# A change to a kernel

A Trainium2 kernel in raw Bass. Each change is traced through the code before it is run; then its result is given, and at the end why.

## The inputs

From the reference program:

~~~python
D_MODEL = 1024
BATCH = 1
SEQ = 256
DEPTH = 2
HEAD_DIM = 64
ROT_DIM = HEAD_DIM // 4
ROPE_THETA = 500000.0
NORM_EPS = 1e-6
Q_BLOCK = 128
D_FF = 2816
NEG_INF = -1e30
A_GROUPS = 4
A_CHUNK = 128
A_WIDTH = A_GROUPS * HEAD_DIM
B_HEADS = 12
B_KV_HEADS = 3
B_WIDTH = B_HEADS * HEAD_DIM
B_KV_WIDTH = B_KV_HEADS * HEAD_DIM
CMP_LEN = 32
CMP_STRIDE = 16
CMP_HIDDEN = 256
SLC_BLOCK = 64
SLC_TOPN = 8
WINDOW = 512
N_BRANCH = 3
FORCE_SCORE = 1e4
C_HEADS = 8
C_WIDTH = C_HEADS * HEAD_DIM
IDX_HEADS = 4
IDX_DIM = 32
IDX_ROT = IDX_DIM // 4
DSA_TOPK = 256
D_HEADS = 8
D_WIDTH = D_HEADS * HEAD_DIM
MOBA_BLOCK = 256
MOBA_TOPK = 3
EVEN_SPLITS = (2 * A_WIDTH, B_WIDTH) + (B_KV_WIDTH,) * 6 + (B_HEADS * N_BRANCH,)
ODD_SPLITS = (C_WIDTH, HEAD_DIM, HEAD_DIM, IDX_HEADS * IDX_DIM, IDX_DIM, IDX_HEADS, D_WIDTH, D_WIDTH, D_WIDTH)
EVEN_IN = sum(EVEN_SPLITS)
ODD_IN = sum(ODD_SPLITS)
MIX_OUT = A_WIDTH + B_WIDTH
N_EVEN = (DEPTH + 1) // 2
N_ODD = DEPTH // 2
DEPTH_2 = 1
def setup_inputs(seed=0):
    out = dict(first_inputs(seed))
    for name, value in second_inputs(seed + 1).items():
        if name != "x":
            out[name + "_2"] = value
    return out
def setup_inputs(seed=0):
    import zlib
    import numpy as np
    out = dict(_drawn_inputs(seed))
    spreads = {}
    factors = {'ev_cmp_pos_k': 4.312,
     'g_mix_2': 3.409,
     'w1_2': 3.445,
     'w2_2': 3.109,
     'a0_2': 3.999,
     'k_k_2': 62.1,
     'k_a_2': 2.902,
     'lnx_g_2': 58.16,
     'lnx_b_2': 40.218,
     'b_rgate_2': 34.49,
     'b_igate_2': 18.587,
     'g_ffn_2': 2.749,
     'b_rg_2': 6.04,
     'b_re_2': 27.786,
     'g_final_2': 28.014,
     'conv_b_2': 7.695,
     'b_ada_f_2': 3.105}
    for name, (base, spread) in spreads.items():
        noise = np.random.default_rng([zlib.crc32(name.encode()), seed]).standard_normal(out[name].shape)
        drawn = base * np.exp(spread * noise) if base else spread * noise
        out[name] = jnp.asarray(drawn.astype(out[name].dtype))
    for name, factor in factors.items():
        out[name] = (out[name] * factor).astype(out[name].dtype)
    return out
~~~

## The kernel

This version passes the check below. Parts that the changes do not touch are left out, as marked.

~~~python
from contextlib import ExitStack
import numpy as np
import concourse.bass as bass
from concourse import mybir
ALU = mybir.AluOpType
ACT = mybir.ActivationFunctionType
F32 = mybir.dt.float32
F32R = mybir.dt.float32r
I32 = mybir.dt.int32
U32 = mybir.dt.uint32
AX = mybir.AxisListType
P = 128
T = 256
D = 1024
NEG = -1e30
RING = 4
SLOT = 2048
# ... lines 18 to 24 stand in the diff
def slot_order():
    o = []
    ada = [0]
    def units(tag, n):
        for u in range(n):
# ... lines 30 to 55 left out
    ("sgu_b", 4),
    ("sgu_wT", 512), ("sgu_n", 256), ("w2k", 128), ("w2v", 128), ("pos_k", 16), ("pos_v", 16),
    ("lw1", 512), ("la1", 512), ("lg1", 1024), ("lw2", 512), ("la2", 512), ("lg2", 512),
    ("wr", 512), ("wi", 512), ("wre", 288), ("bre", 36),
# ... lines 60 to 66 stand in the diff
    for n, w in spec:
        out[n] = (at, w)
        at += w
    return out, at
COFF, NCOL = offsets(COLS)
KOFF, NCON = offsets(CONSTS)
def const_array():
    a = np.zeros((P, NCON), np.float32)
    def put(n, v):
        o, w = KOFF[n]
        a[:v.shape[0], o:o + w] = v.reshape(v.shape[0], w)
    i = np.arange(P)
    put("ident", np.eye(P))
    put("ones", np.ones((P, P)))
    put("bones", (i[:, None] // 64 == i[None, :] // 64) * 1.0)
    put("triT", (i[:, None] <= i[None, :]) * 1.0)
    tri = np.where(i[None, :] <= i[:, None], 0.0, NEG)
    put("madd0", tri)
    put("madd1", np.concatenate([np.zeros((P, P)), tri], 1))
    t = i[:, None, None] + 128 * np.arange(2)[None, :, None]
    ok = (np.arange(15)[None, None, :] * 16 + 31) <= t
    put("cm01", ok * 1.0)
# ... lines 89 to 95 stand in the diff
        lo = (i[:, None] // (2 * m) == i[None, :] // (2 * m)) & (i[:, None] // m % 2 == 1) & (i[None, :] // m % 2 == 0)
        put(f"lv{n}", lo * 1.0)
        put(f"lt{n}", lo.T * 1.0)
    return a
# ... lines 100 to 102 left out
    def wait_ge(self, sem, value):
        if self.seen.get(id(sem), 0) < value:
            self.seen[id(sem)] = value
            self.eng.wait_ge(sem, value)
    def up(self, sem):
        self.count[id(sem)] = self.count.get(id(sem), 0) + 1
        self.last = (sem, self.count[id(sem)])
        return sem, 1
    def own(self):
        if self.last is not None:
            self.wait_ge(*self.last)
# ... lines 114 to 121 left out
    place, before, user, cyc = [], [], {}, 0
# ... lines 123 to 132 left out
def build(nc, W, S, K, XI, POS, OUT):
    with ExitStack() as ctx:
        def sb(name, shape, dt=F32):
            return ctx.enter_context(nc.sbuf_tensor(name, shape, dt))
        def signals(names):
            return [ctx.enter_context(nc.semaphore(n)) for n in names.split()]
# ... lines 139 to 143 left out
        with ExitStack() as c2:
            c2.enter_context(nc.sbuf_tensor("CGAP", [P, COFF["sgu_wT"][0]], F32))
# ... lines 146 to 148 left out
            c2.enter_context(nc.sbuf_tensor("KGAP", [P, NCOL + KOFF["madd0"][0] - COFF["sgu_wT"][0] - 4096 - 1024 - 512], F32))
# ... lines 150 to 152 left out
        SQ = sb("SQ", [P, 8, T])
# ... lines 154 to 156 left out
        small = sb("small", [P, 512])
# ... lines 158 to 160 left out
        with ExitStack() as c2:
# ... lines 162 to 166 left out
            c2.enter_context(nc.sbuf_tensor("WGAP", [P, NAR - 8192 - SRING * 4096], F32))
            WH = c2.enter_context(nc.sbuf_tensor("WH", [P, SRING, SLOT], F32R))
            WL = c2.enter_context(nc.sbuf_tensor("WL", [P, SRING, SLOT], F32R))
        with ExitStack() as c2:
            c2.enter_context(nc.sbuf_tensor("OGAP", [P, 5120], F32))
            OH = c2.enter_context(nc.sbuf_tensor("OH", [P, 8, T], F32R))
            OL = c2.enter_context(nc.sbuf_tensor("OL", [P, 8, T], F32R))
        with ExitStack() as c2:
            EH1 = c2.enter_context(nc.sbuf_tensor("EH1", [P, SLOT], F32R))
            EL1 = c2.enter_context(nc.sbuf_tensor("EL1", [P, SLOT], F32R))
            c2.enter_context(nc.sbuf_tensor("EGAP", [P, NAR - SRING * 4096 - 4096], F32))
            XS = c2.enter_context(nc.sbuf_tensor("XS", [P, 4, 2, 1024], F32R))
            EH0, EH2, EL2, EH3, EL3, EL0 = [c2.enter_context(nc.sbuf_tensor(n, [P, SLOT], F32R)) for n in ("EH0", "EH2", "EL2", "EH3", "EL3", "EL0")]
        with ExitStack() as c2:
            c2.enter_context(nc.sbuf_tensor("MGAP", [P, NAR - 640], F32))
            MK = c2.enter_context(nc.sbuf_tensor("MK", [P, 640], F32R))
        EH, EL = (EH0, EH1, EH2, EH3), (EL0, EL1, EL2, EL3)
        ps = ctx.enter_context(nc.psum_tensor("ps", [P, 8, 512], F32))
        d_pos, d_x, d_cons, d_cols, d_mats, d_out = signals("d_pos d_x d_cons d_cols d_mats d_out")
        d_ring = signals("d_ring0 d_ring1 d_ring2 d_ring3")
        (v_own,) = signals("v_own")
# ... lines 188 to 190 left out
        p_gu, a_silu, v_mul, a_ah, v_al, p_dn, p_res, v_x = signals("p_gu a_silu v_mul a_ah v_al p_dn p_res v_x")
        v_ada, p_ada, v_mod, a_tab, v_tab = signals("v_ada p_ada v_mod a_tab v_tab")
        p_pt, v_z, a_z, p_hT, a_hT, v_hT = signals("p_pt v_z a_z p_hT a_hT v_hT")
        a_mk, p_s, v_nm, a_e, p_t, a_pt, v_pt, p_o, v_o, v_fin = signals("a_mk p_s v_nm a_e p_t a_pt v_pt p_o v_o v_fin")
        p_ot, a_oh, v_ol, p_pr = signals("p_ot a_oh v_ol p_pr")
        g_kv, g_ms, p_kt, a_kt, v_kt, a_uv = signals("g_kv g_ms p_kt a_kt v_kt a_uv")
        a_hid, p_hid, p_kc, p_vb = signals("a_hid p_hid p_kc p_vb")
        p_sg, v_sg, a_gate, p_cs, v_cm, a_ce, v_cp = signals("p_sg v_sg a_gate p_cs v_cm a_ce v_cp")
        p_ct, a_ct, p_co, v_co = signals("p_ct a_ct p_co v_co")
        v_rope2, p_ix, v_ix = signals("v_rope2 p_ix v_ix")
        g_xb, p_w2, v_w2, a_w2, v_sh, v_cv = signals("g_xb p_w2 v_w2 a_w2 v_sh v_cv")
# ... lines 202 to 208 stand in the diff
        p_mr, v_mr, a_mr, g_mr = signals("p_mr v_mr a_mr g_mr")
        p_xt, a_xh, v_xl, p_xs, a_xs, v_xs, a_xw = signals("p_xt a_xh v_xl p_xs a_xs v_xs a_xw")
        p_th, v_oa, a_os, v_os = signals("p_th v_oa a_os v_os")
        d_md = signals("d_md0 d_md1")
# ... lines 213 to 216 left out
        def KC(n, a=None, b=None):
            o, w = KOFF[n]
            a, b = (0, w) if a is None else (a, b)
            return cons[:, o + a:o + b]
        ident = KC("ident")
# ... lines 222 to 269 left out
        def act_split(act, q, *ns):
            for n in ns:
                i = split_slots[n]
                for c in range(4):
# ... lines 274 to 277 left out
                    act.activation(hi(n)[:, c * 512:c * 512 + 512], ring[:, i % RING, c * 512:c * 512 + 512], ACT.Copy).then_inc(*q.up(a_wh))
# ... lines 279 to 298 left out
        def act_norm(act, q, tag, x, between=(), nextf=ACT.Silu):
# ... lines 300 to 312 left out
            if tag in SPLIT_NORM:
                for i in range(4):
                    q.wait_ge(v_xn, 4 * NORMED[tag] + i + 1)
                    act.activation(HH[:, 2 * i:2 * i + 2, :], SQ[:, 2 * i:2 * i + 2, :], ACT.Copy).then_inc(*q.up(a_hh))
# ... lines 317 to 350 left out
        def act_two_norms(act, q, x):
# ... lines 352 to 362 left out
            for i in range(4):
                q.wait_ge(v_xn, i + 1)
                act.activation(HH[:, 2 * i:2 * i + 2, :], SQ[:, 2 * i:2 * i + 2, :], ACT.Copy).then_inc(*q.up(a_hh))
# ... lines 366 to 404 left out
        def act_late_norm(act, q, tag, x, gain, before=(), between=(), columns=False):
# ... lines 406 to 431 left out
        def dve_late_norm(v, q, tag, before=(), between=(), columns=False):
# ... lines 433 to 506 left out
        def act_units(act, q, tag, extra=None):
            n, h0, d0 = 11, half0(tag), down0(tag)
            for i in range(2 * n):
# ... lines 510 to 516 left out
                act.activation(AH[:, si, :], AF[:, si, 0, :], ACT.Copy).then_inc(*q.up(a_ah))
# ... lines 518 to 520 left out
        def dve_units(v, q, tag, extra=None):
            n, h0, d0 = 11, half0(tag), down0(tag)
            for i in range(2 * n):
# ... lines 524 to 528 left out
                v.tensor_tensor(AF[:, si], ps[:, b, :].rearrange("p (a t) -> p a t", a=2), RS[:, :].unsqueeze(1).broadcast_to([P, 2, T]), ALU.mult).then_inc(*q.up(v_gu))
# ... lines 530 to 581 left out
        def dve_tables(v, q):
# ... lines 583 to 587 left out
                ins = v.tensor_scalar(ang[:, th * 8:(th + 1) * 8], KC("inv"), posf[:, th:th + 1], None, ALU.mult)
# ... lines 589 to 597 left out
            c2 = float(np.float32(np.round((2 * np.pi - c1) * 2 ** 20) / 2 ** 20))
# ... lines 599 to 1005 left out
        def act_even(act, q):
            copy_heads(act, q, QN, 12, 0, [0, 1], 0)
            act_masks(act, q)
            for w in range(2):
                for h in range(3):
                    i = 3 * w + h
                    q.wait_ge(p_kt, i + 1)
                    act.activation(kct[0:64, w, h, :], ps[0:64, 2 + i % 2, 0:T], ACT.Copy).then_inc(*q.up(a_kt))
# ... lines 1014 to 1027 left out
            for a in range(2):
                q.wait_ge(p_ct, a + 1)
                act.activation(pct[:, a], ps[:, 6 + a, 0:384].rearrange("p (g t) -> p g t", g=3), ACT.Copy).then_inc(*q.up(a_ct))
            act_attention(act, q, even_items, 0, 0, ePT)
        def dve_even(v, q):
# ... lines 1033 to 1065 left out
            v.tensor_tensor(sw, sw, KC("triT").unsqueeze(1).broadcast_to([P, 4, 128]), ALU.mult).then_inc(*q.up(v_ev))
# ... lines 1067 to 1092 left out
            for a in range(2):
# ... lines 1094 to 1102 left out
                v.tensor_tensor(pv, pv, cst[:, 0, a, :].unsqueeze(2).broadcast_to([P, 12, 15]), ALU.subtract).then_inc(*q.up(v_cm))
# ... lines 1104 to 1112 left out
            for a in range(2):
                ov = ps[:, 4:6, :].rearrange("p b (h d) -> p (b h) d", d=64)[:, 0:12, :]
                q.wait_ge(p_co, a + 1)
                v.tensor_tensor(Ob[:, a], ov, cst[:, 1, a, :].unsqueeze(2).broadcast_to([P, 12, 64]), ALU.mult).then_inc(*q.up(v_co))
            def finish(v, q, item, o, r):
# ... lines 1118 to 1120 left out
                v.tensor_tensor(otmp, o, r.unsqueeze(2).broadcast_to([P, 4, 64]), ALU.mult).then_inc(*q.up(v_o))
# ... lines 1122 to 1125 left out
        def pool_even(pool, q):
            z_done(q, 0)
            for a in range(2):
                for w in range(2):
                    src = eZ[:, a, 1664 + 192 * w:1664 + 192 * (w + 1)].rearrange("p (h d) -> p h d", h=3)
                    pool.tensor_copy(kv2[:, a, w], src.unsqueeze(2).broadcast_to([P, 3, 2, 64])).then_inc(*q.up(g_kv))
# ... lines 1132 to 1201 left out
        def dve_odd(v, q):
# ... lines 1203 to 1212 left out
            for th in range(2):
# ... lines 1214 to 1226 left out
                v.tensor_tensor(w_, w_, KC("madd%d" % th), ALU.add).then_inc(*q.up(v_own))
            def topk():
                for th in range(2):
# ... lines 1230 to 1240 left out
                    v.tensor_tensor(ms, w_, KC("madd%d" % th), ALU.add).then_inc(*q.up(v_ix))
                    if th == 1:
                        yield
            def finish(v, q, item, o, r):
                br, th, heads = item[0], item[1], item[2]
                h0 = heads[0] + 8 * br
                v.tensor_tensor(Oh[:, th, h0:h0 + 4, :], o, r.unsqueeze(2).broadcast_to([P, 4, 64]), ALU.mult).then_inc(*q.up(v_o))
            dve_attention(v, q, odd_items, ITEMS0, CHUNKS0, oPT, finish, topk())
        get = carve((4096, RB + 4096))
        RKV = get(12 * T).rearrange("p (c t) -> p c t", c=12)
# ... lines 1251 to 1253 left out
        SG = get(16 * T).rearrange("p (c t) -> p c t", c=16)
        get = carve((0, 4096), (4096 + 36 * T + 12, NAR))
        MG = get(2048).rearrange("p (c t) -> p c t", c=8)
        XX = get(2048).rearrange("p (i t) -> p i t", i=16)
# ... lines 1258 to 1263 left out
        AI = get(4 * T).rearrange("p (c t) -> p c t", c=4)
# ... lines 1265 to 1271 left out
        GXt = GXf.rearrange("p (c j w t) -> p c j w t", c=4, j=2, w=2)
        GM = get(16 * 512).rearrange("p (i n) -> p i n", i=16)
        d4 = SQ[:, 4:8, :]
        CU = SQ[:, 0:4, :]
        PP = xm[:, 4:8, :]
        Rr, Kr, Vr = RKV[:, 0:4, :], RKV[:, 4:8, :], RKV[:, 8:12, :]
        KKn = AR[:, 2048:3072].rearrange("p (c t) -> p c t", c=4)
# ... lines 1279 to 1293 stand in the diff
        def half_bank(b0, c):
# ... lines 1295 to 1300 stand in the diff
                q.wait_ge(v_wl, n + 1)
                if g < 4:
                    q.wait_ge(v_x, 20 + b + 1)
                elif g - 4 < 8:
# ... lines 1305 to 1307 left out
                for j in range(2):
                    for k in range(8):
                        c = slice(k * 256 + j * 128, k * 256 + j * 128 + 128)
                        q.wait_ge(v_hl, 4 * SPLIT_NORM["mix2"] + k // 2 + 1)
                        m = mm3(pe, ps[:, b, j * T:(j + 1) * T], hi(n)[:, c], lo(n)[:, c], HH[:, k, :], HL[:, k, :], k == 0, k == 7)
                m.then_inc(*q.up(p_w2))
        def act_win2(act, q):
            n0 = at[("win2", 0)]
            for g in range(18):
# ... lines 1317 to 1320 left out
                if g >= 8:
                    q.wait_ge(p_w2, g + 1)
                    if g >= 10:
                        q.wait_ge(v_sh, 3)
                        q.wait_ge(v_cv, 2)
                        act.activation(SG[:, c - 20:c - 18, :], pv, ACT.Sigmoid).then_inc(*q.up(a_w2))
                    else:
                        act.activation(GB[:, c - 16:c - 14, :], pv, ACT.Gelu_apprx_tanh).then_inc(*q.up(a_w2))
        def dve_win2(v, q):
            n0 = at[("win2", 0)]
            for g in range(18):
# ... lines 1332 to 1335 left out
                if g < 8:
                    q.wait_ge(p_w2, g + 1)
                    v.tensor_copy(RKV[:, c:c + 2, :] if g < 6 else XB[:, c - 12:c - 10, 3:T + 3], pv).then_inc(*q.up(v_w2))
                if g in (6, 7, 8):
# ... lines 1340 to 1342 left out
                    v.tensor_tensor(SG[:, 12:16, 1:T], X[:, :, 0:T - 1], X[:, :, 1:T], ALU.subtract).then_inc(*q.up(v_own))
                    v.tensor_scalar(SG[:, 12:16, 0:1], X[:, :, 0:1], -1.0, None, ALU.mult).then_inc(*q.up(v_own))
# ... lines 1345 to 1349 left out
                if g in (8, 9):
                    q.wait_ge(g_xb, 1)
                    for i in (2 * g - 16, 2 * g - 15):
                        q.own()
                        v.tensor_scalar(SG[:, 8 + i, :], XB[:, i, 0:T], C("conv_w", 4 * i, 4 * i + 1), C("conv_b", i, i + 1), ALU.mult, ALU.add).then_inc(*q.up(v_own))
# ... lines 1355 to 1374 left out
        def projected(q, tag, n):
            s = ("pb", "pa").index(tag)
            q.wait_ge(*((p_raw, 4 + 2 * s + n // 2 + 1) if n % 2 else (p_pp, 2 * s + n // 2 + 1)))
        def pe_heads_sum(pe, q, src):
            for c in range(4):
                m = pe.matmul(half_bank(4, c), KC("bones"), src[:, c, :], start=True, stop=True)
            m.then_inc(*q.up(p_wk))
        def pe_second(pe, q):
# ... lines 1383 to 1388 left out
            for n, (w1, w2, r, dst, mix) in enumerate(LORAS):
                if n:
                    q.wait_ge(a_l1, n)
                for k in range(8):
                    q.wait_ge(v_mx, 8 * n + k + 1)
# ... lines 1394 to 1403 left out
            pe_heads_sum(pe, q, d4)
            q.wait_ge(v_wk, 4)
            pe_proj_p(pe, q, "pb", GB, 0, lambda b: (a_gr, 2 * b + 2))
            q.wait_ge(v_wk, 6)
# ... lines 1408 to 1448 stand in the diff
                    if n > 1:
                        q.wait_ge(a_n1, 4 * n - 8 + s + 1)
                    for w in range(4):
# ... lines 1452 to 1474 stand in the diff
            def out(h, j):
# ... lines 1476 to 1495 stand in the diff
                m = pe.matmul(ps[r0:r0 + 64, 6, c * 64:c * 64 + 64], TM["b"][:, 0, c, r0:r0 + 64], SA[:, 0, h, :], start=False, stop=True, skip_group_check=True)
# ... lines 1497 to 1503 stand in the diff
            q.wait_ge(v_un, 1)
            for h in range(8):
                r0, c = 64 * (h % 2), h // 2
                m = pe.matmul(ps[:, 1 + h % 2, c * 64:c * 64 + 64], WT[r0:r0 + 64, c, :], UT[r0:r0 + 64, c, :], start=False, stop=True, skip_group_check=True)
            m.then_inc(*q.up(p_sa))
            v_out(1)
            for h in range(8):
                r0, c = 64 * (h % 2), h // 2
                pe.matmul(out(h, 1), GXt[r0:r0 + 64, c, 1, 1, :], UT[r0:r0 + 64, c, :], start=False, stop=False, skip_group_check=True)
# ... lines 1513 to 1519 left out
            q.wait_ge(v_ya, 2)
            pe_proj_p(pe, q, "pa", Y, 4, lambda b: (v_yc, 2))
        def act_second(act, q):
# ... lines 1523 to 1526 left out
            for n, (w1, w2, r, dst, mix) in enumerate(LORAS):
# ... lines 1528 to 1530 left out
                act.activation(lr[0:r, :], ps[0:r, 4, 0:T], (ACT.Tanh, ACT.Copy, ACT.Sigmoid)[n]).then_inc(*q.up(a_l1))
                q.wait_ge(p_l2, n + 1)
                for c in range(4):
                    if n < 2:
                        act.activation(dst[:, c, :], half_bank(5, c), ACT.Sigmoid, bias=C(("w0", "a0")[n], c, c + 1)).then_inc(*q.up(a_l2))
                    else:
                        act.activation(dst[:, c, :], half_bank(5, c), ACT.Copy).then_inc(*q.up(a_l2))
                if n == 0:
                    q.wait_ge(v_wk, 1)
                    act.activation(GR, GR, ACT.Tanh).then_inc(*q.up(a_wk))
            q.wait_ge(v_wk, 2)
            act.activation(A_, A_, ACT.Sqrt).then_inc(*q.up(a_wk))
            act.activation(GR, GR, ACT.Sqrt).then_inc(*q.up(a_wk))
            q.wait_ge(v_wk, 5)
            act.activation(d4, d4, ACT.Sqrt).then_inc(*q.up(a_wk))
            q.wait_ge(v_wk, 7)
            act.activation(emid, mid[:, :, 1], ACT.Exp)
            act.activation(LW, LW, ACT.Exp).then_inc(*q.up(a_wk))
            act.activation(PP, CU, ACT.Exp).then_inc(*q.up(a_wk))
            q.own()
# ... lines 1551 to 1567 stand in the diff
            q.wait_ge(p_sa, 2)
            act.activation(SA[:, 1].rearrange("p (c r) v -> p c r v", r=2), ps[:, 1:3, 0:256].rearrange("p r (c v) -> p c r v", c=4), ACT.Copy).then_inc(*q.up(a_sa))
            for j in range(2):
                q.wait_ge(v_yc, j + 1)
                act.activation(YS[:, j, :], YC[:, j, :], ACT.Square).then_inc(*q.up(a_ys))
                q.wait_ge(v_yv, j + 1)
                act.activation(gst[:, 1, j, :], gst[:, 1, j, :], ACT.Sqrt).then_inc(*q.up(a_yr))
            for n in range(4):
                q.wait_ge(v_mg, n + 1)
                act.activation(OH[:, 2 * n:2 * n + 2, :], MG[:, 2 * n:2 * n + 2, :], ACT.Copy).then_inc(*q.up(a_mh))
        def dve_second(v, q):
            def lora_mix(n):
                if n == 2:
                    q.wait_ge(p_l1, 1)
                for k in range(8):
                    v.scalar_tensor_tensor(out=LORAS[n][4][:, k, :], in0=DX[:, k, :], scalar=C("mu_wag", 8 * n + k, 8 * n + k + 1), in1=SQ[:, k, :],
                                           op0=ALU.mult, op1=ALU.add).then_inc(*q.up(v_mx))
            q.wait_ge(p_w2, 18)
# ... lines 1586 to 1595 left out
            q.wait_ge(a_wk, 1)
# ... lines 1597 to 1609 left out
            v.tensor_tensor(d4, KKn, KKn, ALU.mult).then_inc(*q.up(v_wk))
# ... lines 1611 to 1613 left out
            q.wait_ge(a_wk, 3)
# ... lines 1615 to 1622 left out
            q.wait_ge(p_wk, 1)
            v.tensor_scalar(d4, pv45, 1e-12, None, ALU.add).then_inc(*q.up(v_wk))
# ... lines 1625 to 1629 left out
            v.scalar_tensor_tensor(out=Kr, in0=kf, scalar=1.0, in1=Kr, op0=ALU.add, op1=ALU.mult).then_inc(*q.up(v_own))
# ... lines 1631 to 1634 left out
            q.wait_ge(a_wk, 4)
            v.reciprocal(d4, d4).then_inc(*q.up(v_own))
            q.own()
            v.tensor_tensor(KKn, KKn, d4, ALU.mult).then_inc(*q.up(v_own))
            q.wait_ge(a_l2, 4)
            v.tensor_scalar(LW, LW, -float(np.exp(-0.5)), None, ALU.mult).then_inc(*q.up(v_own))
            q.own()
            for c in range(4):
                ins = v.tensor_tensor_scan(CU[:, c, :], KC("seg"), LW[:, c, :], 0.0, ALU.mult, ALU.add)
# ... lines 1644 to 1648 left out
            for c in range(4):
                ins = v.tensor_tensor(CUj[:, c], CUj[:, c], mid[:, c, :].unsqueeze(2).broadcast_to([P, 2, 128]), ALU.subtract)
            ins.then_inc(*q.up(v_own))
            q.own()
# ... lines 1653 to 1658 stand in the diff
                v.scalar_tensor_tensor(out=GXt[:, c, :, 0, :], in0=KKj[:, c], scalar=-1.0, in1=LW[:, c, :].rearrange("p (j t) -> p j t", j=2),
                                       op0=ALU.mult, op1=ALU.mult)
                ins = v.tensor_tensor(GXt[:, c, :, 1, :], Rr[:, c, :].rearrange("p (j t) -> p j t", j=2), PP[:, c, :].rearrange("p (j t) -> p j t", j=2), ALU.mult)
            ins.then_inc(*q.up(v_own))
            v.tensor_tensor(AI, KKn, AI, ALU.mult).then_inc(*q.up(v_own))
            q.own()
# ... lines 1665 to 1699 stand in the diff
                        v.scalar_tensor_tensor(out=BN[:, c, :], in0=BN[:, c, :], scalar=C("lnx_b", c, c + 1), in1=GG[:, c, :], op0=ALU.add, op1=ALU.mult)
                if n == 3:
                    for c in range(4):
                        v.tensor_scalar(GG[:, c, :], GG[:, c, :], C("lnx_g", c, c + 1), None, ALU.mult)
            q.wait_ge(p_sa, 1)
            v.tensor_copy(SA[:, 0].rearrange("p h v -> p (h v)"), ps[:, 0, :]).then_inc(*q.up(v_sa))
            q.wait_ge(p_un, 1)
            v.tensor_tensor(UT, ps[:, 6, 0:256].rearrange("p (c v) -> p c v", c=4), PPe.unsqueeze(2).broadcast_to([P, 4, 64]), ALU.mult).then_inc(*q.up(v_un))
# ... lines 1708 to 1715 left out
            def norm_mean(j):
                q.wait_ge(p_wk, 5 + j)
# ... lines 1718 to 1731 left out
            def norm_out(j):
# ... lines 1733 to 1735 left out
                v.tensor_tensor(Y[:, :, t], bank4(3 * j), GG[:, :, t], ALU.mult).then_inc(*q.up(v_own))
                q.own()
                v.tensor_tensor(Y[:, :, t], Y[:, :, t], BN[:, :, t], ALU.add).then_inc(*q.up(v_ya))
# ... lines 1739 to 1744 left out
            for n in range(4):
                c = slice(2 * n, 2 * n + 2)
                projected(q, "pa", n)
                v.tensor_tensor(SG[:, c, :], SG[:, c, :], ps[:, 4 + n, :].rearrange("p (c t) -> p c t", c=2), ALU.mult).then_inc(*q.up(v_own))
                q.own()
                v.tensor_tensor(MG[:, c, :], MG[:, c, :], SG[:, c, :], ALU.add).then_inc(*q.up(v_mg))
                q.wait_ge(a_mh, n + 1)
                v.tensor_tensor(OL[:, c, :], MG[:, c, :], OH[:, c, :].bitcast(F32), ALU.subtract).then_inc(*q.up(v_ml))
# ... lines 1753 to 1794 left out
        def pool_tables(pool, q):
            q.wait_ge(v_ml, 4)
# ... lines 1797 to 1803 left out
        def pe_routing(pe, q):
            q.wait_ge(v_mg, 4)
# ... lines 1806 to 1857 left out
        def act_routing(act, q):
            for n in range(4):
                q.wait_ge(p_xt, n + 1)
                act.activation(XK[:, 0, n // 2, (n % 2) * 512:(n % 2) * 512 + 512], ps[:, n, :], ACT.Copy).then_inc(*q.up(a_xh))
            q.wait_ge(p_mr, 2)
            act.activation(CB[0:32, :], ps[0:32, 6, 0:1].broadcast_to([32, 128]), ACT.Copy).then_inc(*q.up(a_mr))
            q.wait_ge(v_mr, 2)
            act.activation(eg, eg, ACT.Exp).then_inc(*q.up(a_mr))
            for k in range(8):
# ... lines 1867 to 1871 left out
                act.activation(XSk[:, :, 0, k, :], ps[:, 2 + (2 * k) % 6, :].rearrange("p (j s) -> p j s", j=4), ACT.Copy).then_inc(*q.up(a_xs))
        def dve_routing(v, q):
            b4 = st8[:, 0, :].unsqueeze(2).broadcast_to([P, 2, 4])
            q.wait_ge(p_mr, 1)
            v.tensor_tensor(LG, ps[:, 4:6, 0:36], C("bre").unsqueeze(1).broadcast_to([P, 2, 36]), ALU.add).then_inc(*q.up(v_mr))
# ... lines 1877 to 1891 left out
            v.tensor_tensor(EL_, le, gm1.unsqueeze(3).broadcast_to([P, 2, 4, 8]), ALU.add).then_inc(*q.up(v_own))
# ... lines 1893 to 1932 left out
            v.tensor_tensor(ELf, ELf, M8[:, :, 0:1].broadcast_to([P, 2, 32]), ALU.subtract).then_inc(*q.up(v_own))
# ... lines 1934 to 1956 left out
            v.tensor_tensor(ELf, ELf, st8[:, 2, :].unsqueeze(2).broadcast_to([P, 2, 32]), ALU.mult).then_inc(*q.up(v_mr))
            sorted_low(7)
        def dve_masks(v, q):
# ... lines 1960 to 1973 left out
            v.tensor_tensor(A2, blocks, first_.unsqueeze(1).broadcast_to([P, 4, 32]), ALU.is_equal).then_inc(*q.up(v_own))
# ... lines 1975 to 1979 left out
            v.tensor_tensor(S1, S1, experts.unsqueeze(1).broadcast_to([P, 3, 32]), ALU.mult).then_inc(*q.up(v_own))
# ... lines 1981 to 1998 left out
        def act_expert_split(act, q, n):
# ... lines 2000 to 2002 left out
            for c in range(2):
                s = slice(c * 1024, c * 1024 + 1024)
                act.activation(h[:, s], ring[:, i % RING, s], ACT.Copy).then_inc(*q.up(a_wh))
# ... lines 2006 to 2016 left out
        def pe_experts(pe, q):
# ... lines 2018 to 2059 left out
            for j in range(4):
                for c in range(8):
                    for h in range(2):
                        q.wait_ge((a_os, v_os)[h], j + 1)
                        m = pe.matmul(half_bank(0, c), XSk[:, j, h, c, :], Cv[:, j, :], start=j == 0 and h == 0 and c % 2 == 0, stop=j == 3 and h == 1,
                                      skip_group_check=True)
                    if j == 3 and c % 2:
                        m.then_inc(*q.up(p_res))
        def act_experts(act, q):
            for u in range(PASSES + 2):
# ... lines 2070 to 2077 left out
                if 0 <= i < PASSES:
# ... lines 2079 to 2081 left out
                    act.activation(acc[:, i % 2, :], ps[:, 2, (i % 2) * 256:(i % 2) * 256 + 256], ACT.Copy).then_inc(*q.up(a_ah))
                if u == 0:
                    for b in range(2):
                        q.wait_ge(p_mr, 6)
                        act.activation(GT[:, 512 * b:512 * b + 512], ps[:, 6 + b, :], ACT.Copy).then_inc(*q.up(a_mr))
                if u + 1 < N_EXP:
# ... lines 2088 to 2094 left out
                    act.activation(XW[:, w % 2, :], XS[:, bass.ds(j, 1), :, :].rearrange("p j h n -> p (j h n)"), ACT.Copy).then_inc(*q.up(a_xw))
                if u + 2 < PASSES:
                    act_expert_split(act, q, 2 * u + 4)
                if u >= PASSES - 2:
# ... lines 2099 to 2102 left out
                    act.activation(XS[:, j, 0, :], OA[:, j, :], ACT.Copy).then_inc(*q.up(a_os))
# ... lines 2104 to 2185 left out
        def scalar_program(act):
# ... lines 2187 to 2217 left out
            q.wait_ge(v_ml, 4)
# ... lines 2219 to 2291 left out
                    ins.then_inc(*q.up(v_x))
            dve_norm(v, q, "final", gm[:, 16:24], MOD[:, 48:56])
        def gpsimd_program(pool):
            q = Line(pool)
# ... lines 2296 to 2304 stand in the diff
            sp_.dma_start(XT[:, :, :], XI).then_inc(d_x, 16)
            for n in range(order.index(("moea", 0))):
                if n >= RING:
                    q.wait_ge(*slot_read(n - RING))
# ... lines 2309 to 2376 left out
def pack_cols(i):
    a = np.zeros((P, NCOL), np.float32)
    def put(n, v):
        o, w = COFF[n]
        a[:v.shape[0], o:o + w] = v.reshape(v.shape[0], w)
# ... lines 2382 to 2437 left out
~~~

## The check

Each version is built for the chip and then run in the instruction-level simulator with its race detector on. The run must end, and the outputs must be finite and agree with the reference within bounds. A version can fail by a data race, a semaphore race, a deadlock, NaN or inf, wrong values, a read of memory that it has not written, or a refusal by the build. The simulator fills memory that was never written with NaN and refuses most reads of bytes that still belong to an earlier tile.

## Change 1, to the kernel above

~~~diff
--- before.py
+++ after.py
@@ -18,7 +18,7 @@
 def ada_at(tag, u):
     return tag in ("f1_0", "f2_0", "f1_1", "f2_1") and u < 10 and (tag != "f1_0" or u > 7)
 SPLIT_TAGS = {a + b for a in ("f1_0", "f2_0", "f1_1", "f2_1") for b in "gud"} | {"evin", "evout", "odin", "odout", "win2", "wout2"}
-NAR = 30000
+NAR = 29984
 SRING = 5
 N_EXP = 32
 PASSES = N_EXP + 3
@@ -60,7 +60,7 @@
 ]
 CONSTS = [
     ("ident", 128), ("ones", 128), ("bones", 128), ("triT", 128), ("madd0", 128), ("madd1", 256),
-    ("cm01", 30), ("cmadd", 30), ("inv", 8), ("gmask", 256), ("seg", 256),
+    ("cm01", 30), ("cmadd", 30), ("inv", 8), ("gnot", 384), ("seg", 256),
 ] + [(f"lv{m}", 128) for m in range(7)] + [(f"lt{m}", 128) for m in range(7)]
 def offsets(spec):
     at, out = 0, {}
@@ -89,7 +89,7 @@
     put("cmadd", np.where(ok, 0.0, NEG))
     inv = np.float32(500000.0) ** (-np.arange(0, 16, 2, dtype=np.float32) / np.float32(16))
     put("inv", np.broadcast_to(inv[None, :], (P, 8)))
-    put("gmask", np.stack([i[:, None] < i[None, :], i[:, None] <= i[None, :]], 1) * 1.0)
+    put("gnot", np.stack([i[:, None] > i[None, :], i[:, None] >= i[None, :], i[:, None] > i[None, :]], 1) * 1.0)
     put("seg", np.broadcast_to((np.arange(256) % 128 != 0)[None, :] * 1.0, (P, 256)))
     for n in range(7):
         m = 1 << n
@@ -202,7 +202,7 @@
         p_gr, a_gr, v_mx, p_l1, a_l1, p_l2, a_l2 = signals("p_gr a_gr v_mx p_l1 a_l1 p_l2 a_l2")
         p_pp, p_tm, v_tm, a_tm, v_pb, p_gm, v_gm4, v_tt = signals("p_pp p_tm v_tm a_tm v_pb p_gm v_gm4 v_tt")
         p_n1, a_n1, p_n2, v_n2, a_av, a_wt, p_sa, v_sa, a_sa, v_un = signals("p_n1 a_n1 p_n2 v_n2 a_av a_wt p_sa v_sa a_sa v_un")
-        g_gm, p_un, v_ya, v_mg, a_mh, v_ml = signals("g_gm p_un v_ya v_mg a_mh v_ml")
+        a_gm, p_un, v_ya, v_mg, a_mh, v_ml = signals("a_gm p_un v_ya v_mg a_mh v_ml")
         v_yc, a_ys, v_yv, a_yr, v_yn, p_yt = signals("v_yc a_ys v_yv a_yr v_yn p_yt")
         v_wk, a_wk, p_wk = signals("v_wk a_wk p_wk")
         (v_ev,) = signals("v_ev")
@@ -1279,15 +1279,16 @@
         PPe, mid, emid = small[:, 472:476], small[:, 476:484].rearrange("p (c j) -> p c j", j=2), small[:, 484:488]
         TM = {nm: x.rearrange("p c t -> p (c t)").rearrange("p (j c t) -> p j c t", j=2, c=4)
               for nm, x in zip("bkav", (LW, xm[:, 0:4, :], xm[:, 4:8, :], SQ[:, 0:4, :]))}
-        SA = d4.rearrange("p c t -> p (c t)").rearrange("p (j h v) -> p j h v", j=2, h=8)
+        SA = RKV[:, 4:8, :].rearrange("p c t -> p (c t)").rearrange("p (j h v) -> p j h v", j=2, h=8)
         UT = lr.rearrange("p (c v) -> p c v", c=4)
         TN = XG[:, 0:2048].rearrange("p (i t) -> p i t", i=16)
-        TTt = RKV[:, 4:12, :].rearrange("p c t -> p (c t)").rearrange("p (i t) -> p i t", i=16)
+        TT2 = [x.rearrange("p c t -> p (c t)").rearrange("p (i t) -> p i t", i=8) for x in (Rr, d4)]
         AV = AI.rearrange("p c t -> p (c t)").rearrange("p (i v) -> p i v", i=16)
         WT = XX[:, 0:4, :]
         YC = XX[:, 8:16, :].rearrange("p i t -> p (i t)").rearrange("p (j n) -> p j n", j=2)
         YS = TN[:, 0:8, :].rearrange("p i t -> p (i t)").rearrange("p (j n) -> p j n", j=2)
-        Y = RKV[:, 0:4, :]
+        Y = Vr
+        zcol = small[:, 502:503]
         gst = small[:, 128:160].rearrange("p (k j h) -> p k j h", k=2, j=2)
         pv45 = ps[:, 4:6, :].rearrange("p b (c t) -> p (b c) t", c=2)
         LORAS = (("lw1", "lw2", 64, LW, xm), ("la1", "la2", 64, AI, xk), ("lg1", "lg2", 128, GG, xm))
@@ -1295,6 +1296,12 @@
             return ps[:, b0 + c // 2, (c % 2) * T:(c % 2) * T + T]
         def bank4(b):
             return ps[:, b, :].rearrange("p (w t) -> p w t", w=4)
+        def mi(h, j):
+            return 8 * (h // 4) + 4 * (h % 2) + 2 * (h // 2 % 2) + j
+        def TT(i):
+            return TT2[i // 8][:, i % 8, :]
+        def TT4(s):
+            return TT2[s // 2][:, 4 * (s % 2):4 * (s % 2) + 4, :]
         def pe_win2(pe, q):
             for g in range(18):
                 n, b = at[("win2", g)], g % 4
@@ -1408,41 +1415,40 @@
             q.wait_ge(v_wk, 5)
             pe_heads_sum(pe, q, kf)
             q.wait_ge(v_wk, 8)
-            for n, x in enumerate((AI[:, :, 0:128], Kr[:, :, 0:128], GXt[:, :, 1, 0, :], Vr[:, :, 0:128], Vr[:, :, 128:256])):
+            q.wait_ge(v_pb, 4)
+            for way in range(2):
+                for c in range(4):
+                    for j in range(2):
+                        for r in range(2):
+                            i, r0 = mi(2 * c + r, j), 64 * r
+                            a, b = GXt[r0:r0 + 64, c, j, 0, :], AI[r0:r0 + 64, c, 128 * j:128 * j + 128]
+                            m = pe.matmul(ps[:, 4 * way + i // 4, (i % 4) * 128:(i % 4) * 128 + 128], (b, a)[way], (a, b)[way], start=True, stop=True, skip_group_check=True)
+                    if c % 2:
+                        m.then_inc(*q.up(p_gm))
+            def token_major(n):
+                x = (AI[:, :, 0:128], Kr[:, :, 0:128], GXt[:, :, 1, 0, :], Vr[:, :, 0:128], Vr[:, :, 128:256])[n]
+                q.wait_ge(v_n2, 4)
                 if n == 4:
                     q.wait_ge(v_tm, 1)
                 for c in range(4):
                     m = pe.transpose(ps[:, 4 + n % 4, c * 128:(c + 1) * 128], x[:, c, :], ident)
                 m.then_inc(*q.up(p_tm))
-            def a_times_v(i):
-                h, j = divmod(i, 2)
-                q.wait_ge(v_gm4, i + 1)
-                return pe.matmul(ps[:, 5 + i // 8, (i % 8) * 64:(i % 8) * 64 + 64], GM[:, i, 256:384], TM["v"][:, j, h // 2, 64 * (h % 2):64 * (h % 2) + 64],
-                                 start=True, stop=True)
-            q.wait_ge(v_tm, 3)
-            q.wait_ge(a_tm, 2)
-            q.wait_ge(v_pb, 4)
-            for h in range(8):
-                r0, c = 64 * (h % 2), h // 2
+            q.wait_ge(v_tt, 5)
+            for c in range(4):
                 for j in range(2):
-                    i = 2 * h + j
-                    b = 3 * (h % 2) + 4 * j
-                    rr = GXt[r0:r0 + 64, c, j].rearrange("p w t -> p (w t)")
-                    if i >= 4:
-                        q.wait_ge(v_gm4, i - 3)
-                    pe.matmul(ps[:, b, 0:256], AI[r0:r0 + 64, c, 128 * j:128 * j + 128], rr, start=True, stop=True)
-                    pe.matmul(ps[:, b, 256:512], Kr[r0:r0 + 64, c, 128 * j:128 * j + 128], rr, start=True, stop=True).then_inc(*q.up(p_gm))
-                    if i >= 4:
-                        a_times_v(i - 4)
-            for i in range(12, 16):
-                m = a_times_v(i)
-            m.then_inc(*q.up(p_wk))
-            q.wait_ge(v_tt, 1)
-            for s in range(4):
-                for w in range(4):
-                    m = pe.matmul(ps[:, s, w * 128:(w + 1) * 128], GM[:, 4 * s + w, 0:128], ident, start=True, stop=True)
-                m.then_inc(*q.up(p_n1))
-            q.wait_ge(a_av, 2)
+                    for r in range(2):
+                        r0, b, n = 64 * r, 2 * r + j, 4 * c + 2 * j + r
+                        rr = GXt[r0:r0 + 64, c, j].rearrange("p w t -> p (w t)")
+                        q.wait_ge(a_gm, n + 1 if c else 4)
+                        pe.matmul(ps[:, b, 0:128], AI[r0:r0 + 64, c, 128 * j:128 * j + 128], rr[:, 128:256], start=True, stop=True, skip_group_check=True)
+                        pe.matmul(ps[:, b, 128:384], Kr[r0:r0 + 64, c, 128 * j:128 * j + 128], rr, start=True, stop=True, skip_group_check=True).then_inc(*q.up(p_gm))
+                if c == 0:
+                    for n in range(4):
+                        token_major(n)
+                if c == 1:
+                    token_major(4)
+            q.wait_ge(v_tm, 5)
+            q.wait_ge(a_gm, 20)
             for n in range(1, 7):
                 for s in range(4):
                     q.wait_ge(v_n2, 4 * n - 4 + s + 1)
@@ -1452,23 +1458,32 @@
                         i = 4 * s + w
                         m = pe.matmul(ps[:, s, w * 128:(w + 1) * 128], GM[:, i, 0:128], TN[:, i, :], start=True, stop=True)
                     m.then_inc(*q.up(p_n1))
+                if n == 6:
+                    q.wait_ge(v_n2, 24)
+                    q.wait_ge(v_gm4, 4)
+                    for h in range(8):
+                        for j in range(2):
+                            i = mi(h, j)
+                            m = pe.matmul(ps[:, 4 + 2 * (i // 8), (i % 8) * 64:(i % 8) * 64 + 64], GM[:, i, 256:384], TM["v"][:, j, h // 2, 64 * (h % 2):64 * (h % 2) + 64],
+                                          start=True, stop=True)
+                    m.then_inc(*q.up(p_wk))
                 for s in range(4):
                     e = 4 * n - 4 + s
                     b1, b2 = 4 + (2 * s) % 4, 5 + (2 * s) % 4
                     q.wait_ge(a_n1, e + 1)
                     if e >= 2:
-                        q.wait_ge(v_tt, e)
+                        q.wait_ge(v_tt, e + 4)
                     for w in range(4):
                         i = 4 * s + w
-                        m = pe.matmul(ps[:, b2, w * 128:(w + 1) * 128], XX[:, i, :], TTt[:, i, :], start=True, stop=True)
+                        m = pe.matmul(ps[:, b2, w * 128:(w + 1) * 128], XX[:, i, :], TT(i), start=True, stop=True)
                     if n < 6:
                         if e >= 2:
                             q.wait_ge(v_n2, 4 + e - 1)
                         for w in range(4):
                             i = 4 * s + w
-                            m = pe.matmul(ps[:, b1, w * 128:(w + 1) * 128], TTt[:, i, :], XX[:, i, :], start=True, stop=True)
+                            m = pe.matmul(ps[:, b1, w * 128:(w + 1) * 128], TT(i), XX[:, i, :], start=True, stop=True)
                     m.then_inc(*q.up(p_n2))
-            q.wait_ge(v_n2, 24)
+            q.wait_ge(a_av, 2)
             for h in range(8):
                 r0, c = 64 * (h % 2), h // 2
                 pe.matmul(ps[r0:r0 + 64, 6, c * 64:c * 64 + 64], TM["k"][:, 0, c, r0:r0 + 64], TM["v"][:, 0, c, r0:r0 + 64], start=h < 2, stop=False, skip_group_check=True)
@@ -1476,20 +1491,20 @@
                 return ps[:, 5 + 2 * (h % 2), (h // 2) * 64:(h // 2) * 64 + 64] if j else ps[:, 4, h * 64:h * 64 + 64]
             def v_out(j):
                 for h in range(8):
-                    pe.matmul(out(h, j), GM[:, 2 * h + j, 384:512], TM["v"][:, j, h // 2, 64 * (h % 2):64 * (h % 2) + 64],
+                    pe.matmul(out(h, j), GM[:, mi(h, j), 384:512], TM["v"][:, j, h // 2, 64 * (h % 2):64 * (h % 2) + 64],
                               start=h < 1 + j, stop=False, skip_group_check=True)
             def sa_out(j):
                 for h in range(8):
-                    m = pe.matmul(out(h, j), GM[:, 2 * h + j, 128:256], SA[:, j, h, :], start=False, stop=True, skip_group_check=True)
+                    m = pe.matmul(out(h, j), GM[:, mi(h, j), 128:256], SA[:, j, h, :], start=False, stop=True, skip_group_check=True)
                 m.then_inc(*q.up(p_wk))
             v_out(0)
-            q.wait_ge(v_tt, 25)
+            q.wait_ge(v_tt, 29)
             q.wait_ge(a_n1, 24)
             for h in range(8):
-                m = pe.matmul(ps[:, 0, h * 64:h * 64 + 64], TTt[:, 2 * h, :], AV[:, 2 * h, :], start=True, stop=True)
+                m = pe.matmul(ps[:, 0, h * 64:h * 64 + 64], TT(mi(h, 0)), AV[:, mi(h, 0), :], start=True, stop=True)
             m.then_inc(*q.up(p_sa))
             for h in range(8):
-                pe.matmul(ps[:, 1 + h % 2, (h // 2) * 64:(h // 2) * 64 + 64], TTt[:, 2 * h + 1, :], AV[:, 2 * h + 1, :], start=h < 2, stop=False, skip_group_check=True)
+                pe.matmul(ps[:, 1 + h % 2, (h // 2) * 64:(h // 2) * 64 + 64], TT(mi(h, 1)), AV[:, mi(h, 1), :], start=h < 2, stop=False, skip_group_check=True)
             q.wait_ge(v_sa, 1)
             for h in range(8):
                 r0, c = 64 * (h % 2), h // 2
@@ -1497,7 +1512,7 @@
             m.then_inc(*q.up(p_un))
             for h in range(8):
                 r0, c = 64 * (h % 2), h // 2
-                m = pe.matmul(ps[r0:r0 + 64, 3, c * 128:c * 128 + 128], TM["a"][:, 1, c, r0:r0 + 64], TTt[:, 2 * h + 1, :], start=True, stop=True, skip_group_check=True)
+                m = pe.matmul(ps[r0:r0 + 64, 3, c * 128:c * 128 + 128], TM["a"][:, 1, c, r0:r0 + 64], TT(mi(h, 1)), start=True, stop=True, skip_group_check=True)
             m.then_inc(*q.up(p_wk))
             sa_out(0)
             q.wait_ge(a_wt, 1)
@@ -1551,17 +1566,21 @@
             act.activation(CU, CU, ACT.Exp, scale=-1.0).then_inc(*q.up(a_wk))
             q.wait_ge(p_raw, 6)
             act.activation(TN, ident.unsqueeze(1).broadcast_to([P, 16, 128]), ACT.Copy).then_inc(*q.up(a_wk))
-            q.wait_ge(p_tm, 2)
-            act.activation(TM["k"][:, 0], bank4(5), ACT.Copy).then_inc(*q.up(a_tm))
-            q.wait_ge(p_tm, 4)
-            act.activation(TM["v"][:, 0], bank4(7), ACT.Copy).then_inc(*q.up(a_tm))
-            q.wait_ge(p_wk, 3)
-            for b in range(2):
-                act.activation(AV[:, 8 * b:8 * b + 8, :], ps[:, 5 + b, :].rearrange("p (i v) -> p i v", i=8), ACT.Copy).then_inc(*q.up(a_av))
+            act.activation(TT2[1], ident.unsqueeze(1).broadcast_to([P, 8, 128]), ACT.Copy).then_inc(*q.up(a_wk))
+            for s in range(4):
+                q.wait_ge(p_gm, s // 2 + 1)
+                act.activation(GM[:, 4 * s:4 * s + 4, 0:128], bank4(s), ACT.Copy).then_inc(*q.up(a_gm))
+            for n in range(16):
+                c, j, r = n // 4, n // 2 % 2, n % 2
+                q.wait_ge(p_gm, 4 + n + 1)
+                act.activation(GM[:, mi(2 * c + r, j), 128:512], ps[:, 2 * r + j, 0:384], ACT.Copy).then_inc(*q.up(a_gm))
             for e in range(24):
                 s = e % 4
                 q.wait_ge(p_n1, 4 + e + 1)
                 act.activation(XX[:, 4 * s:4 * s + 4, :], bank4(s), ACT.Copy).then_inc(*q.up(a_n1))
+            q.wait_ge(p_wk, 3)
+            for b in range(2):
+                act.activation(AV[:, 8 * b:8 * b + 8, :], ps[:, 4 + 2 * b, :].rearrange("p (i v) -> p i v", i=8), ACT.Copy).then_inc(*q.up(a_av))
             act.activation(warm, epsc, ACT.Sqrt)
             q.wait_ge(p_wk, 4)
             act.activation(WT, bank4(3), ACT.Copy).then_inc(*q.up(a_wt))
@@ -1653,6 +1672,9 @@
             v.tensor_tensor(LW, CU, LW, ALU.subtract).then_inc(*q.up(v_wk))
             q.wait_ge(p_wk, 2)
             v.tensor_tensor(BN, pv45, Vr, ALU.mult).then_inc(*q.up(v_own))
+            for n in range(4):
+                projected(q, "pb", n)
+                v.tensor_tensor(MG[:, 2 * n:2 * n + 2, :], SG[:, 8 + 2 * n:10 + 2 * n, :], ps[:, n, :].rearrange("p (c t) -> p c t", c=2), ALU.mult).then_inc(*q.up(v_pb))
             q.wait_ge(a_wk, 7)
             KKj = KKn.rearrange("p c (j t) -> p c j t", j=2)
             for c in range(4):
@@ -1665,35 +1687,33 @@
             v.tensor_tensor(AI, AI, CU, ALU.mult).then_inc(*q.up(v_own))
             v.tensor_tensor(Kr, Kr, CU, ALU.mult).then_inc(*q.up(v_own))
             v.tensor_tensor(PPe, PP[:, :, 127], emid, ALU.mult).then_inc(*q.up(v_wk))
-            for n, (x, b) in enumerate(((TM["b"][:, 0], 4), (TM["a"][:, 1], 6), (TM["v"][:, 1], 4))):
-                q.wait_ge(p_tm, (1, 3, 5)[n])
-                v.tensor_copy(x, bank4(b)).then_inc(*q.up(v_tm))
-            for n in range(4):
-                projected(q, "pb", n)
-                v.tensor_tensor(MG[:, 2 * n:2 * n + 2, :], SG[:, 8 + 2 * n:10 + 2 * n, :], ps[:, n, :].rearrange("p (c t) -> p c t", c=2), ALU.mult).then_inc(*q.up(v_pb))
-            q.wait_ge(g_gm, 1)
-            for i in range(16):
-                q.wait_ge(p_gm, i + 1)
-                v.copy_predicated(GM[:, i, :].rearrange("p (w n) -> p w n", w=2), KC("gmask").bitcast(U32).unsqueeze(1).broadcast_to([P, 2, 256]),
-                                  ps[:, 3 * (i // 2 % 2) + 4 * (i % 2), :].rearrange("p (w n) -> p w n", w=2)).then_inc(*q.up(v_gm4))
-            q.own()
-            v.tensor_copy(TTt, ident.unsqueeze(1).broadcast_to([P, 16, 128])).then_inc(*q.up(v_tt))
-            q.own()
+            q.own()
+            v.tensor_copy(TT2[0], ident.unsqueeze(1).broadcast_to([P, 8, 128])).then_inc(*q.up(v_tt))
+            v.memset(zcol, 0.0).then_inc(*q.up(v_own))
+            q.own()
+            q.wait_ge(a_wk, 9)
             for s in range(4):
-                i = slice(4 * s, 4 * s + 4)
-                v.copy_predicated(TTt[:, i, :], KC("lt0").bitcast(U32).unsqueeze(1).broadcast_to([P, 4, 128]), GM[:, i, 0:128])
-                q.wait_ge(a_wk, 8)
-                q.wait_ge(p_n1, s + 1)
-                v.copy_predicated(TN[:, i, :], KC("lv0").bitcast(U32).unsqueeze(1).broadcast_to([P, 4, 128]), bank4(s)).then_inc(*q.up(v_n2))
+                q.wait_ge(p_gm, s // 2 + 1)
+                v.copy_predicated(TT4(s), KC("lt0").bitcast(U32).unsqueeze(1).broadcast_to([P, 4, 128]), bank4(s)).then_inc(*q.up(v_tt))
+            for s in range(4):
+                q.wait_ge(p_gm, s // 2 + 3)
+                v.copy_predicated(TN[:, 4 * s:4 * s + 4, :], KC("lv0").bitcast(U32).unsqueeze(1).broadcast_to([P, 4, 128]), bank4(4 + s)).then_inc(*q.up(v_n2))
+            for n, x in enumerate((TM["b"][:, 0], TM["k"][:, 0], TM["a"][:, 1], TM["v"][:, 0], TM["v"][:, 1])):
+                q.wait_ge(p_tm, n + 1)
+                v.tensor_copy(x, bank4(4 + n % 4)).then_inc(*q.up(v_tm))
             for n in range(1, 7):
                 lv = KC(f"lv{n}").bitcast(U32).unsqueeze(1).broadcast_to([P, 4, 128])
                 lt = KC(f"lt{n}").bitcast(U32).unsqueeze(1).broadcast_to([P, 4, 128])
                 for s in range(4):
                     i = slice(4 * s, 4 * s + 4)
                     q.wait_ge(p_n2, 4 * n - 4 + s + 1)
-                    v.copy_predicated(TTt[:, i, :], lt, bank4(5 + (2 * s) % 4)).then_inc(*q.up(v_tt))
+                    v.copy_predicated(TT4(s), lt, bank4(5 + (2 * s) % 4)).then_inc(*q.up(v_tt))
                     if n < 6:
                         v.copy_predicated(TN[:, i, :], lv, bank4(4 + (2 * s) % 4)).then_inc(*q.up(v_n2))
+                if n < 5:
+                    q.wait_ge(a_gm, 20)
+                    v.copy_predicated(GM[:, 4 * n - 4:4 * n, 128:512], KC("gnot").bitcast(U32).unsqueeze(1).broadcast_to([P, 4, 384]),
+                                      zcol.unsqueeze(2).broadcast_to([P, 4, 384])).then_inc(*q.up(v_gm4))
                 if n == 2:
                     q.wait_ge(a_l2, 12)
                     for c in range(4):
@@ -2296,9 +2316,6 @@
             pool_even(pool, q)
             q.wait_ge(v_x, 24)
             pool.memset(XB[:, :, 0:3], 0.0).then_inc(*q.up(g_xb))
-            q.wait_ge(p_w2, 18)
-            q.wait_ge(v_mx, 24)
-            pool.memset(GM, 0.0).then_inc(*q.up(g_gm))
             pool_tables(pool, q)
         def sync_program(sp_):
             q = Line(sp_)
~~~

### Trace

1. The hunks in order.
- `NAR` goes from 30000 to 29984. The arenas sized from it each shrink by 16 floats.
- `gmask` (256) becomes `gnot` (384).
- Signal `g_gm` becomes `a_gm`.
- `SA` moves from `d4` to `RKV[:, 4:8]`, and `Y` moves to `Vr`. `TTt` becomes `TT2` over `Rr` and `d4`. `zcol = small[:, 502:503]` is new, as are `mi`, `TT` and `TT4`.
- PE gets a two-way product into banks 0-7 on `p_gm`, with transposes delayed into `token_major`. The G products go to banks 0-3 and A·V is moved to n == 6. The four `p_n1` transposes are removed, and the `v_tt` waits are shifted by 4.
- ACT fills `TT2[1]` and copies PSUM into `GM` on `a_gm`. The `AV` copy comes after the 24 `XX` copies.
- DVE does `v_pb` earlier, seeds `TT2[0]` and `TN`, copies all five token-major tiles, and masks `GM` with `zcol`.
- The Pool memset of `GM` is removed.

2. Space. Constants gain 128 floats (512 bytes) and the arena loses 64 bytes, so growth is 448 bytes per partition. `WGAP` is 29984 - 8192 - 20480 = 1312, still positive. The full total and the lines carving `GM` and `XG` are partly left out, so no sum is formed.

3. Does `mi` keep row tiles apart in PSUM? With h = 2c + r, mi = 8(c//2) + 4r + 2(c%2) + j. For c = 0 and 1, r = 0 fills i = 0..3 (bank 0) and r = 1 fills 4..7 (bank 1). For c = 2 and 3, banks 2 and 3. The Trainium skill warns that different row tiles must not write one bank at once; here r always picks another bank. The second phase uses `b = 2 * r + j`, again apart.

4. `p_gm` counts. Way 0 increments at c = 1 and 3 (values 1, 2); way 1 gives 3, 4. ACT and DVE wait `s // 2 + 1` for banks 0-3, and DVE waits `s // 2 + 3` for banks 4-7. Both match. The later phase gives 4 + n + 1, as ACT waits.

5. Bank reuse in the later phase. For n = 4 (c = 1, bank 0) PE waits `a_gm` 5, which is ACT's copy of n = 0 (4 + 0 + 1). For n = 15 it waits 16, the copy of n = 11. For c = 0 it waits 4, and `v_tt` 5 covers DVE's reads of banks 0-3. These are ordered.

6. Banks before the first product. DVE reads banks 0-3 for "pb" and signals `v_pb` up to 4; PE waits `v_pb` 4 before way 0. DVE's read of `pv45` for `BN` precedes that on the same queue, so way 1 in banks 4 and 5 is ordered too. `token_major` waits `v_n2` 4, after DVE's reads of banks 4-7. Its fifth transpose, into bank 4, waits `v_tm` 1.

7. Seeds and names. `TT2[0]` lies on `Rr`, last read by the `GXt` product, which precedes on DVE; `q.own()` stands between. `TT2[1]` lies on `d4`, which DVE finished before the `v_wk` 7 that ACT waited for. The new ACT copy makes the `TN` fill the eighth and this the ninth `a_wk`; DVE waits 9. `zcol` is memset and then waited through `own()`. Whether column 502 of `small` has another user stands in lines left out.

8. Mask meaning. `gnot` is (>, >=, >) for columns 128:256, 256:384 and 384:512, the complement of the old keeps (<=, <, <=). Columns 0:128 stay unmasked. The level masks `lv` and `lt` take only the lower-left block, and block-diagonal T brings in only that block of A, so the unmasked remainder is dropped. Shapes agree: [P,4,384] for output, mask and broadcast `zcol`.

9. `v_tt` and `v_n2`. `v_tt` is 1 after the copy and 5 after four predicated writes; write e makes it e + 6. PE at e waits e + 4, the write of e - 2, which is right for the bank pair. The last value is 29, as waited. `v_n2` is 4 + 20 = 24, as waited at n == 6.

10. The removed block carries increments with it: `m.then_inc(*q.up(p_n1))` ran four times under `for s in range(4)` with `GM[:, 4 * s + w, 0:128], ident`. DVE's matching wait `q.wait_ge(p_n1, s + 1)` is also gone. Who else counted those four? ACT still has, as an unchanged context line, `q.wait_ge(p_n1, 4 + e + 1)` for e in range(24).

11. Run it by hand. In PE's n = 1, s = 0..3 each end with `m.then_inc(*q.up(p_n1))`, so `p_n1` reaches 4. PE is not at n = 6, so it enters the second s loop with e = 0: `q.wait_ge(a_n1, e + 1)` needs `a_n1` 1. ACT raises `a_n1` only after `XX` copy e = 0, which first waits `p_n1` >= 5. The fifth increment belongs to n = 2, s = 0, behind PE's blocked wait.

12. Could another increment supply the missing one? Before the change, DVE waited `p_n1` at s + 1 for the four transposes and ACT at 4 + e + 1 for the loop. That fits exactly 4 + 24 increments and nothing earlier. The new way products signal `p_gm`. At the last trip ACT would want 28 where PE makes only 24. Left-out lines of `pe_second` that precede the old transposes cannot have added to that count. DVE stops as well, at `p_n2` 1.

13. Does ACT reach that wait? It needs `p_gm` up to 20. PE's second phase depends on `v_tt` 5, `v_n2` 4, `v_tm` 1 and `a_gm`. None of these depends on `a_n1`, so the phase completes. PE then passes `v_tm` 5 and `a_gm` 20 and makes its four `p_n1`.

14. Weighing. The accesses before the stall are ordered as followed above, apart from unseen users of `small` column 502. The mutual wait of PE on `a_n1` 1 and ACT on `p_n1` 5 occurs on every schedule. The forecast is a hang at the first doubling level.

Verdict before the run: it deadlocks (chance of passing: 2 in 100).

### Result

The version failed with a data race.

~~~text
PsumBankConflict: PSUM bank conflict (core 0): Activation READ(ps) and the earlier DVE READ(ps) both use PSUM bank 0, partitions 0-31, and nothing orders them: the earlier instruction is DVE instruction #1845 and engine Activation is only synchronized with DVE instructions through #1842.
Prior Instruction I-18524 : DVE CopyPredicated wait:S[p_gm]>=1 out=[dt.float32@AR_set+4096:[[29984, 128], [1, 512]]] in=[dt.uint32@cons_set+2500:[[3396, 128], [0, 4], [1, 128]], dt.float32@ps_set:[[4096, 128], [1, 512]]]  update:S[v_tt]++1
Current Instruction I-13651 : ACT Activation wait:S[p_gm]>=1 out=[dt.float32@AR_set+21772:[[29984, 128], [512, 4], [1, 128]]] in=[dt.float32@ps_set:[[4096, 128], [1, 512]], 0, 1, 0] func=ActivationFunctionType.Copy  update:S[a_gm]++1
~~~

## Trying a fix

The earlier instruction, DVE #1845, is the first `v.copy_predicated(TT4(s), ...)`; the current one is ACT's first `GM[:, 4 * s:4 * s + 4, 0:128]` copy. Both read `bank4(0)` and both wait only for `p_gm` 1. ACT knows DVE through #1842, likely the `PPe` product with `v_wk` 8. The change added both readers of banks 0-3 without an edge between them; two engines may not read one bank at once. DVE's read of bank s raises `v_tt` to s + 2, so ACT must wait for that. Reversing the order would also serve, but PE needs both reads anyway. The same block has a second slip: with the four transposes gone, `p_n1` ends at 24, while ACT asks for `4 + e + 1`, up to 28 (steps 10 to 12). The copy for e needs `e + 1`.

~~~diff
--- before.py
+++ after.py
@@ -1570,4 +1570,5 @@
             for s in range(4):
                 q.wait_ge(p_gm, s // 2 + 1)
+                q.wait_ge(v_tt, s + 2)
                 act.activation(GM[:, 4 * s:4 * s + 4, 0:128], bank4(s), ACT.Copy).then_inc(*q.up(a_gm))
             for n in range(16):
@@ -1577,5 +1578,5 @@
             for e in range(24):
                 s = e % 4
-                q.wait_ge(p_n1, 4 + e + 1)
+                q.wait_ge(p_n1, e + 1)
                 act.activation(XX[:, 4 * s:4 * s + 4, :], bank4(s), ACT.Copy).then_inc(*q.up(a_n1))
             q.wait_ge(p_wk, 3)
~~~

`v_tt` is 1 after the identity copy and s + 2 after DVE's read of bank s, so every ACT read of banks 0-3 follows DVE's. DVE needs `a_wk` 9 first, which ACT has already issued, so no cycle arises. `p_n1` then matches its 24 increments. Later, ACT stays on banks 0-3 while DVE reads 4-7, and `AV` uses 4 and 6 against 5 and 7. The remaining risk is unseen users of `small` column 502 or of `MG`'s bytes. Chance of passing: 84 in 100.

The patched version failed with a data race.

~~~text
RaceCondition: Single-core race (core 0)
WRITE(OH) without proper synchronization with prior op READ(AR) which is PE instruction #9307, but this WRITE is only synchronized with PE instructions through #9302.
Prior Instruction I-10127 :  PE Matmult out=[dt.float32@ps_set+3840:[[4096, 128], [1, 256]]] in=[dt.float32@AR_set+6144:[[29984, 128], [1, 256]], dt.float32@ring_set+2432:[[8192, 128], [1, 128]]] start_tensor_calc=True stop_tensor_calc=False tile_size=(128, 128) tile_position=(0, 0) 
Current Instruction I-13761 : ACT Activation wait:S[v_mg]>=3 out=[dt.float32r@OH_set+1024:[[2048, 128], [1, 512]]] in=[dt.float32@AR_set+1024:[[29984, 128], [1, 512]], 0, 1, 0] func=ActivationFunctionType.Copy  update:S[a_mh]++1
~~~

### A second try, on top of the first

The run passes the PSUM conflict and the doubling levels, so the first try's cause held; a fault that they hid now shows. The earlier read is PE #9307, a `pa` product on `AR` 6144; the write is ACT's `OH` copy for n = 2. `RKV` starts at `AR` 4096, so `Rr` is 4096 to 5119, `Kr` to 6143 and `Vr` to 7167. `OH` follows `OGAP` at 5120 to 7167, and its n = 2 part is 6144 to 6655. That copy waits for `v_mg` 3, while group 3 of `pa` still reads `Y`. The change set this off with `Y = Vr`; `RKV[:, 0:4]` lay below `OH`. `Y` must leave `OH`'s bytes. `Rr` serves: it holds `TT2[0]`, whose last PE reads precede `p_wk` 4, and `norm_mean(0)` waits for 5. A wait before `OH` would instead stall ACT on all of `pa`.

~~~diff
--- before.py
+++ after.py
@@ -1288,5 +1288,5 @@
         YC = XX[:, 8:16, :].rearrange("p i t -> p (i t)").rearrange("p (j n) -> p j n", j=2)
         YS = TN[:, 0:8, :].rearrange("p i t -> p (i t)").rearrange("p (j n) -> p j n", j=2)
-        Y = Vr
+        Y = Rr
         zcol = small[:, 502:503]
         gst = small[:, 128:160].rearrange("p (k j h) -> p k j h", k=2, j=2)
~~~

`Y` returns to `AR` 4096 to 5119, where no part of `OH` lies. DVE writes it only in `norm_out`, likely after `norm_mean`'s wait for `p_wk` 5, and PE issues every `TT` product before that increment. `SA` in `Kr` does lie under `OH`, but its PE reads end before `pa`. No count or space total changes. Wrong values, or another overlap later in left-out lines, remain possible. Chance of passing: 88 in 100.

The patched version passed the check.

The run confirms both patches together, not on a chip; no run tested the `p_n1` hunk alone. They cure the faults: `v_tt` s + 2 orders the two bank reads and leaves the older `p_gm` wait redundant, and `Y = Rr` ends the overlap with `OH`. Given up are the overlap of the two reads of one bank and one line of the change. DVE waiting for `a_gm` s + 1 would do as well.

## Why change 1 failed

The first deciding rule is in the message and in the Trainium skill's PSUM page: two engines may not use one bank and quadrant at once, reads against reads included. Before the change DVE alone read each masked product from PSUM, through `copy_predicated` into `GM`, so no second reader existed. A chip would be harmed if the reads overlap: that page reports a collision error and mostly wrong data for the readers.

The second rule is that tensors laid over the same bytes need an order between the last read through one name and the first write through the other. `v_mg` n + 1 orders ACT only after the `pa` groups already consumed, and the message shows group 3 still reading `Y`, from its first chunk; the body of `pe_proj_p` is left out. `Y` below `OH` made that enough before the change.

The `p_n1` wait needs a third: a wait may not ask for more increments than its producer can make before it depends on the waiter.

The trace in hindsight. Step 4 set the faulty pair side by side, "ACT and DVE wait `s // 2 + 1` for banks 0-3", and closed it with "Both match". It compared counts with the producer and assumed that two readers of one bank need no order. Step 5 tested only PE's reuse against the readers, and step 14 then called the earlier accesses ordered. Step 3 had even cited the bank warning, but only for PE writes. Step 8 also has a slip that does not bear on the fault: `lt` is `lo.T`, so it takes the upper-right block, and only `lv` takes the lower-left one.

Step 1 noted that `Y` moves to `Vr`, but no step laid the new place against `OH`, though `OGAP` and the `carve` call for `RKV` are printed. The first try's forecast missed it too, naming only `small` and `MG` as risks.

Steps 10 to 13 found another fault that holds by recount. The race is met earlier, so the hang was not run. The patched version has `q.wait_ge(p_n1, e + 1)`.

To carry over. When a change makes ACT and DVE both consume a PE result, list every engine's reads per PSUM bank and demand an order, different banks or different quadrants between the two readers, besides matching each wait to PE's count. When it moves a buffer, compare its new bytes with every tensor laid over the same arena, and find an order for each overlap.
